# A change to a kernel

A Trainium2 kernel in raw Bass. Each change is traced through the code before it is run; then its result is given, and at the end why.

## The inputs

From the reference program:

~~~python
D_MODEL = 1024
BATCH = 1
SEQ = 256
DEPTH = 2
GRID_W = 64
CTX_LEN = 256
HEAD_DIM = 64
A_HEADS = (D_MODEL // HEAD_DIM) // 2
A_KV_HEADS = 2
A_WIDTH = A_HEADS * HEAD_DIM
B_HEADS = (D_MODEL // HEAD_DIM) // 2
B_WIDTH = B_HEADS * HEAD_DIM
DECAY_LORA = 64
ICLR_LORA = 64
GATE_LORA = 128
C_HEADS = D_MODEL // HEAD_DIM
C_KV_HEADS = 4
C_WIDTH = C_HEADS * HEAD_DIM
WINDOW = 128
Q_BLOCK = 128
D_FF = 2816
N_MOD = 9
ROPE_THETA = 10000.0
EPS = 1e-6
GN_EPS = 64e-5
NEG_BIG = -1e30
A_COLS = A_WIDTH + 2 * A_KV_HEADS * HEAD_DIM
A_SPLITS = (A_WIDTH, A_WIDTH + A_KV_HEADS * HEAD_DIM)
RWKV_COLS = 3 * B_WIDTH + 2 * DECAY_LORA + 2 * ICLR_LORA + GATE_LORA
RWKV_SPLITS = (B_WIDTH, 2 * B_WIDTH, 3 * B_WIDTH, 3 * B_WIDTH + 2 * DECAY_LORA,
               3 * B_WIDTH + 2 * DECAY_LORA + 2 * ICLR_LORA)
EVEN_COLS = A_COLS + RWKV_COLS
ODD_COLS = C_WIDTH + 2 * C_KV_HEADS * HEAD_DIM
ODD_SPLITS = (C_WIDTH, C_WIDTH + C_KV_HEADS * HEAD_DIM)
ATTN_QBLOCK = 128
def setup_inputs(seed=0):
    out = dict(first_inputs(seed))
    for name, value in second_inputs(seed + 1).items():
        if name != "x":
            out[name + "_2"] = value
    return out
def setup_inputs(seed=0):
    import zlib
    import numpy as np
    out = dict(_drawn_inputs(seed))
    spreads = {}
    factors = {'q_gain': 8.0,
     'k_gain': 8.0,
     'rwkv_w2': 4.206,
     'rwkv_k_k': 6.811,
     'rwkv_k_a': 4.948,
     'rwkv_gn_w': 8.0,
     'rwkv_gn_b': 8.0,
     'sink': 8.0,
     'l0_norm_2': 5.519,
     'l0_b_mod_2': 3.897,
     'l0_mla_q_norm_2': 8.0,
     'l0_mla_w_uq_2': 4.408,
     'l0_mla_kv_norm_2': 8.0,
     'l0_mlstm_conv_b_2': 64.0,
     'l0_mlstm_b_i_2': 63.922,
     'l0_mlstm_norm_2': 6.803,
     'l1_norm_2': 3.949,
     'l1_b_mod_2': 4.035,
     'l1_gla_norm_2': 8.0,
     'l1_na_rpb_2': 8.0}
    for name, (base, spread) in spreads.items():
        noise = np.random.default_rng([zlib.crc32(name.encode()), seed]).standard_normal(out[name].shape)
        drawn = base * np.exp(spread * noise) if base else spread * noise
        out[name] = __import__('jax').numpy.asarray(drawn.astype(out[name].dtype))
    for name, factor in factors.items():
        out[name] = (out[name] * factor).astype(out[name].dtype)
    return out
~~~

## The kernel

This version passes the check below. Parts that the changes do not touch are left out, as marked.

~~~python
from contextlib import ExitStack
import numpy as np
import concourse.bass as bass
from concourse import mybir
F32 = mybir.dt.float32
F32R = mybir.dt.float32r
I32 = mybir.dt.int32
ALU = mybir.AluOpType
ACT = mybir.ActivationFunctionType
AX = mybir.AxisListType
P = 128
D = 1024
KT = D // P
TC = 256
T = 2 * TC
TT = T // P
DFF = 2816
FT = DFF // P
GRID_W = 64
HD = 64
# ... lines 21 to 23 left out
RING = 4
# ... lines 25 to 29 left out
CTX, LAT, ALL = (0, TC), (TC, T), (0, T)
# ... lines 31 to 38 left out
TABLES = [("reset", T), ("ident64", HD), ("wmask", 2 * P), ("cosme", TC), ("sinme", TC), ("cosmo", TC), ("sinmo", TC), ("cosmk", TC),
# ... lines 40 to 64 left out
SLAB_AT, N_SLABS = offsets(SLABS)
MULTIPLIED = []
for stage, n in SLABS:
    MULTIPLIED += [(f"ffn_in{stage[-1]}", IN_SLABS), (f"ffn_out{stage[-1]}", OUT_SLABS)] if stage.startswith("ffn") else [(stage, n)]
DONE_AT, _ = offsets(MULTIPLIED)
SPLIT_AT, _ = offsets([(stage, n) for stage, (_, n) in DONE_AT.items()
                       if not stage.startswith(("mods", "mla_up"))])
FIRST_SPLITS = [stage for stage in SPLIT_AT if not stage.startswith("ffn_out")]
def gpsimd_splits(stage):
    return 0 if stage.startswith("ffn_out") else 2 if stage.endswith("_out") else 1
FIRST_AT, _ = offsets([(stage, gpsimd_splits(stage)) for stage in FIRST_SPLITS])
VECTOR_SPLIT_AT, _ = offsets([(stage, n - gpsimd_splits(stage)) for stage, (_, n) in SPLIT_AT.items()])
EARLY = -1
NORMS = [(ALL, 0, KT, 2, 0), (ALL, 3 * KT, 4 * KT, 2, 1), (ALL, 6 * KT, 7 * KT, 4, 2),
         (ALL, 72, 72 + KT, 2, 3), (ALL, 72 + 3 * KT, 72 + 4 * KT, 2, 4), (LAT, 72 + 6 * KT, 72 + 7 * KT, 4, 5),
         (ALL, 144, 144 + KT, 2, 7), (ALL, 168, 168 + KT, 4, 8)]
GAIN_NORMS = [("fgain", 0, 6), ("fn", 4, 9)]
# ... lines 82 to 93 stand in the diff
             ("l1_out", LAT, 168 + 2 * KT)]
# ... lines 95 to 101 stand in the diff
    if which == "odd":
        return [(t, qt) for t in range(8) for qt in (2, 3)]
    if which == "mla":
        return [(t, qt) for t in range(4) for qt in range(TT)]
    return [(t, qt) for t in range(4) for qt in (2, 3)]
def pairs_before(a):
    return sum(len(attention_pairs(which)) for which in ATTENTIONS[:a])
def build(nc, xin, ctx2, condrows, stream_k, stream_f, vecs, consts, tables, small, nabias, out):
    VO, NV = offsets(VECS)
    CO, NCST = offsets(CONSTS)
    TO, _ = offsets(TABLES)
    SO, NS = offsets(SMALL)
    with ExitStack() as ctx:
        def sb(name, shape):
            return ctx.enter_context(nc.sbuf_tensor(name, shape, F32))
        def sem(name):
            return ctx.enter_context(nc.semaphore(name))
        X = sb("residual_stream", [P, KT, T])
        with ExitStack() as shared:
            H_HI = shared.enter_context(nc.sbuf_tensor("input_hi", [P, KT, T], F32R))
            HID = shared.enter_context(nc.sbuf_tensor("hidden_hi_lo", [P, 44, T], F32R))
            shared.enter_context(nc.sbuf_tensor("hidden_work", [P, 6, T], F32))
            H_LO = shared.enter_context(nc.sbuf_tensor("input_lo", [P, KT, T], F32R))
            SPLIT = shared.enter_context(nc.sbuf_tensor("weights_hi_lo", [P, 2, 2, D], F32R))
        H = sb("mixer_io", [P, KT, T])
        BIG = sb("projections", [P, 30, T])
        WORK = sb("work", [P, 28, T])
# ... lines 129 to 140 left out
        banks = ctx.enter_context(nc.psum_tensor("bank", [P, 8, 512], F32))
        pb = [banks[:, i, :] for i in range(8)]
# ... lines 143 to 149 left out
        def C(name, i=0, n=None):
            o, w = CO[name]
            return cst[:, o + i:o + i + (w if n is None else n)]
        def TAB(name, i=0, n=None):
            first = {"cosme": "cosme", "sinme": "cosme", "cosmo": "cosme", "sinmo": "cosme", "cosmk": "cosme",
                     "sinmk": "cosme", "ident64": "reset"}.get(name, name)
            o, w = TO[name][0] - TO[first][0] + 3 * T, TO[name][1]
            return SPARE[:, :, :].rearrange("p a t -> p (a t)")[:, o + i:o + i + (w if n is None else n)]
# ... lines 158 to 160 left out
        def tiles(ap, n=P):
            return ap.rearrange("p (a n) -> p a n", n=n)
        def over(ap, n):
            return ap.unsqueeze(1).to_broadcast([ap.shape[0], n, ap.shape[1]])
        def tok(i):
            return slice(i * P, (i + 1) * P)
# ... lines 167 to 187 left out
        tables_loaded = sem("tables_loaded")
# ... lines 189 to 195 left out
        copied = [sem("tile_copied_by_scalar"), sem("tile_copied_by_vector")]
# ... lines 197 to 202 left out
        heads_ready = sem("heads_ready")
        values_ready = sem("values_by_token_ready")
# ... lines 205 to 209 left out
        turned_copied = sem("transposed_probs_copied")
        mixed = sem("values_mixed")
        mixed_copied = sem("mixed_values_copied")
        mixer_hi, mixer_split = sem("mixer_output_hi_ready"), sem("mixer_output_lo_ready")
        mixer_ready = sem("mixer_output_ready")
# ... lines 215 to 254 left out
        def split_product(pe, out, place, q, x_hi, x_lo, first, last):
            w, weights = slice(q * P, (q + 1) * P), split_place(place)
            pe.matmul(out, weights[:, 0, w], x_hi, start=first, stop=False)
            pe.matmul(out, weights[:, 0, w], x_lo, start=False, stop=False)
            return pe.matmul(out, weights[:, 1, w], x_hi, start=False, stop=last)
# ... lines 260 to 452 left out
        def gain_norm_scalar(act, g, x_ready, x0):
            _, bank, place = GAIN_NORMS[g]
            last_squares(act, LAT, x_ready, x0, None if g else "l0_in")
            root(act, LAT, bank, place)
        def gain_norm_tensor(pe, g):
            sum_squares(pe, LAT, *GAIN_NORMS[g][1:])
        def gain_norm_vector(dve, g):
            gain, bank, place = GAIN_NORMS[g]
            a, b = LAT
            if g == 0:
                first_splits_vector(dve, "l0_in")
            dve.wait_ge(rooted, place + 1)
# ... lines 465 to 480 stand in the diff
                pe.wait_ge(copied[who], linear_copies_before(p, who) - 1)
            first_products(pe, stage, norm, LINEAR_RUNS[p][0][1])
            run = 0
            for r, (steps, cols) in enumerate(LINEAR_RUNS[p]):
# ... lines 485 to 501 stand in the diff
                at = run
                while at < run + steps and at < 4:
                    step(at, None, cols)
                    if beside is not None and at:
                        next(beside, None)
                    at += 1
                turns = 0 if beside is not None else max(0, min(run + steps, n - 2) - at) // 4
# ... lines 509 to 520 left out
        def linear_out(at, i, a, b):
            return BIG[:, at, a:b] if i is None else BIG[:, bass.ds(i * 4 + at, 1), a:b].rearrange("p o t -> p (o t)")
        def linear_scalar(act, p, beside=None):
            stage, n, _ = LINEARS[p]
            n0, p0 = SLAB_AT[stage][0], DONE_AT[stage][0]
            def step(m, i, cols):
                a, b = cols
# ... lines 528 to 535 stand in the diff
            stage, n, _ = LINEARS[p]
            n0, p0, s0 = SLAB_AT[stage][0], DONE_AT[stage][0], SPLIT_AT[stage][0]
            def step(m, i, cols):
# ... lines 539 to 545 stand in the diff
                        dve.tensor_copy(out, pb[m % 4][:, a:b]).then_inc(copied[1], 1)
                    else:
                        dve.tensor_scalar(out, pb[m % 4][:, a:b], linear_scale(p, m), None, ALU.mult).then_inc(copied[1], 1)
            linear_steps(dve, p, step, beside)
        def all_copied(eng, p, who):
            eng.wait_ge(copied[who], linear_copies_before(p + 1, who))
        def add_tile(dve, cols, x, gate, bank, added):
            for s, p, q in segments(cols):
# ... lines 554 to 563 stand in the diff
                    pe.wait_ge(split_ready, i * 4 + (s0 + k - 1))
                    pe.wait_ge(mixer_added, i * 4 + (r * KT + k + 1))
                    for n, kt in enumerate(MIXER_ORDER[r]):
                        if k == 0:
                            pe.wait_ge(mixer_split, r * KT + n + 1)
                        mm = split_product(pe, pb[k][:, a:b], k, kt, OUT_HI[:, kt, a:b], OUT_LO[:, kt, a:b], n == 0,
                                           n == KT - 1)
                    mm.then_inc(slab_done, 1)
        def residual_scalar(act, r):
# ... lines 573 to 583 stand in the diff
                if m >= 3:
                    square_tile(act, (a, b), m - 3, mixer_added, x0)
        def residual_vector(dve, r):
# ... lines 587 to 595 stand in the diff
                    split_lo(dve, m, n0 + m + 2, s0 + m + 3)
# ... lines 597 to 599 left out
        def ffn_loop(eng, f, turn):
            n0, p0, turns = SLAB_AT[f"ffn{f}"][0], DONE_AT[f"ffn_in{f}"][0], FT // 2 - 1
# ... lines 602 to 645 left out
        def ffn_scalar(act, f):
# ... lines 647 to 649 left out
            def turn(i, n, p, t, each, first, last):
                for k in range(4):
# ... lines 652 to 657 left out
                    if k % 2:
                        act.wait_ge(hidden, counted(i, 2 + f * FT + t + j + 1, 2))
                        act.activation(hidden_tile(t + j, i, a, b), HIDDEN[:, j, a:b], ACT.Copy).then_inc(hidden_hi, 1)
# ... lines 661 to 674 left out
        def ffn_vector(dve, f):
# ... lines 676 to 678 left out
            def turn(i, n, p, t, each, first, last):
                for k in range(4):
# ... lines 681 to 690 left out
                    if k % 2:
                        dve.wait_ge(hidden_hi, counted(i, f * FT + t + j + 1, 2))
                        dve.tensor_tensor(hidden_tile(FT + t + j, i, a, b), HIDDEN[:, j, a:b],
                                          hidden_tile(t + j, i, a, b).bitcast(F32), ALU.subtract).then_inc(hidden_split, 1)
# ... lines 695 to 722 left out
        def attention_operands(which, t, b, qt):
# ... lines 724 to 727 left out
            if which == "odd":
                return BIG[rows, t, q], BIG[rows, 8 + t // 4, :], t // 4 * P + HD * b
            if which == "mla":
                return WORK[:, 2 * t + b, q], (EXTRA if b else WORK[:, 8:12, :])[:, t, :], t * P + HD * b
            return BIG[rows, 8 + t, q], BIG[rows, 12 + t, :], t * P + HD * b
# ... lines 733 to 746 stand in the diff
            n = len(pairs)
            pe.wait_ge(heads_ready, a + 1)
            pe.wait_ge(values_ready, a + 1)
            if which == "mla":
                pe.wait_ge(rope_spread, 8)
            for it in range(n + 3):
                if it < n:
                    t, qt = pairs[it]
                    nk = len(key_tiles(which, qt)) * P
                    if it >= 2:
                        pe.wait_ge(probs_ready, u0 + it - 1)
                    for b in range(2):
                        q, k, _ = attention_operands(which, t, b, qt)
                        mm = pe.matmul(pb[2 * (it % 2) + b][:, 0:nk], q, k[:, 0:nk], start=True, stop=True)
                    mm.then_inc(scores_ready, 1)
                u = it - 2
                if 0 <= u < n:
                    pe.wait_ge(probs_scaled, u0 + u + 1)
                    if u >= 1:
# ... lines 766 to 786 stand in the diff
            n = len(pairs)
            if which == "odd":
                dve.wait_ge(tables_loaded, 16 * 2)
            if which == "na":
                dve.wait_ge(nab_loaded, 16)
            for it in range(n + 4):
                if it < n:
                    t, qt = pairs[it]
                    nk = len(key_tiles(which, qt)) * P
                    sc, st = banks[:, 2 * (it % 2):2 * (it % 2) + 2, :], stat[:, it % 2, :, :]
# ... lines 797 to 803 stand in the diff
                        dve.tensor_tensor(sc[:, :, TC:T], sc[:, :, TC:T], bias, ALU.add)
                        dve.drain()
                    ins = dve.tensor_reduce(st[:, 0, :], sc[:, :, 0:nk], AX.X, ALU.max, negate=True)
                    if which == "odd":
# ... lines 808 to 817 left out
                if 0 <= u < n:
                    nk = len(key_tiles(which, pairs[u][1])) * P
                    st = stat[:, u % 2, :, :]
                    dve.wait_ge(probs_ready, u0 + u + 1)
                    if which == "odd":
                        dve.tensor_tensor(st[:, 4, :], st[:, 4, :], st[:, 3, :], ALU.add)
                        dve.drain()
                        if pairs[u][1] == 3:
                            dve.scalar_tensor_tensor(out=st[:, 4, :], in0=st[:, 2, :], scalar=C("padkeys"), in1=st[:, 4, :],
                                                     op0=ALU.mult, op1=ALU.add)
                            dve.drain()
# ... lines 829 to 850 stand in the diff
                    st = stat[:, it % 2, :, :]
                    act.wait_ge(max_ready, u0 + it + 1)
                    if it >= 2:
                        act.wait_ge(probs_turned, u0 + it - 1)
                    if which == "odd":
# ... lines 856 to 862 stand in the diff
                if 0 <= u < n:
                    nk = len(key_tiles(which, pairs[u][1])) * P
# ... lines 865 to 871 stand in the diff
        q_turned, q_rotated, k_turned = sem("query_half_ready"), sem("queries_rotated"), sem("key_half_ready")
# ... lines 873 to 876 left out
        def rotate(dve, jobs, scale, scratch, turned, late=False):
            for i, (x, bank, cos, sin) in enumerate(jobs):
                tmp = scratch[:, i, :]
                dve.scalar_tensor_tensor(out=tmp[:, 0:TC], in0=x[:, TC:T], scalar=scale, in1=cos, op0=ALU.mult,
                                         op1=ALU.mult)
                dve.wait_ge(turned, i + 1)
                dve.scalar_tensor_tensor(out=tmp[:, TC:T], in0=bank[:, TC:T], scalar=scale, in1=sin, op0=ALU.mult,
                                         op1=ALU.mult)
            dve.drain()
            for i, (x, _, _, _) in enumerate(jobs):
                if late:
                    dve.tensor_tensor(x[:, TC:TC + P], scratch[:, i, P:TC], scratch[:, i, TC + P:T], ALU.add)
                else:
                    dve.tensor_tensor(x[:, TC:T], scratch[:, i, 0:TC], scratch[:, i, TC:T], ALU.add)
        def turn_values(pe, src, n, bank0):
            for tt in range(TT):
                for j in range(n):
                    mm = pe.transpose(pb[bank0 + tt][:, j * P:(j + 1) * P], src[:, j, tt * P:(tt + 1) * P], C("ident"))
            return mm
        def even_heads_scalar(act):
# ... lines 897 to 905 left out
            for i in range(5):
                act.activation(pb[i][:, :], WORK[:, 20 + i, :], ACT.Exp, scale=-0.5).then_inc(qk_rooted, 1)
            act.wait_ge(values_turned, 1)
            act.activation(BIG[:, 28, :], pb[5][:, :], ACT.Copy).then_inc(values_ready, 1)
            for n in range(2):
                wkv_decays_scalar(act, n)
        def even_heads_tensor(pe):
# ... lines 913 to 915 left out
            for i in range(5):
                pe.wait_ge(qk_squared, i + 1)
                pe.matmul(pb[i][:, :], C("blk"), WORK[:, 20 + i, :], start=True, stop=True).then_inc(qk_summed, 1)
            for tt in range(TT):
                mm = pe.transpose(pb[5][:, tt * P:(tt + 1) * P], BIG[:, EVEN_Q + 5, tt * P:(tt + 1) * P], C("ident"))
            mm.then_inc(values_turned, 1)
            for i in range(5):
                pe.wait_ge(qk_normed, i + 1)
                pe.matmul(pb[i][:, TC:T], C("rot"), BIG[:, EVEN_Q + i, TC:T], start=True, stop=True).then_inc(qk_turned, 1)
        def even_heads_vector(dve):
            dve.wait_ge(tables_loaded, 16)
# ... lines 927 to 933 left out
            dve.drain()
# ... lines 935 to 961 stand in the diff
            all_copied(act, 2, 1)
# ... lines 963 to 965 left out
            for i, n in enumerate((3, 2)):
# ... lines 967 to 969 left out
                act.activation(pb[6 + i][:, :], WORK[:, 5 + i, :], ACT.Exp, scale=-0.5).then_inc(qk_rooted, 1)
# ... lines 971 to 973 left out
            for h in range(8):
                act.wait_ge(slab_done, UPD + h // 2 + 1)
                act.activation(WORK[:, h, :], pb[h][:, :], ACT.Copy, scale=96 ** -0.5).then_inc(q_copied, 1)
            act.wait_ge(slab_done, UPD + 5)
            for t in range(4):
                act.activation(WORK[0:HD, 8 + t, :], pb[t][0:HD, :], ACT.Copy)
                act.activation(EXTRA[HD:P, t, :], pb[t][HD:P, :], ACT.Copy).then_inc(k_copied, 1)
            act.wait_ge(values_turned, 3)
            for tt in range(TT):
                ins = act.activation(WORK[:, 12 + tt, :], pb[4 + tt][:, :], ACT.Copy)
            ins.then_inc(values_ready, 1)
            act.wait_ge(heads_ready, 3)
            for t in range(4):
                act.activation(WORK[HD:P, 8 + t, :], BIG[HD:P, 29, :], ACT.Copy).then_inc(rope_spread, 1)
        def mla_heads_tensor(pe):
# ... lines 989 to 991 left out
            pe.matmul(pb[5][0:ROWS, :], C("sel_f"), BIG[:, 29, :], start=True, stop=True).then_inc(gates_summed, 1)
# ... lines 993 to 1020 left out
            for h in range(8):
                pe.wait_ge(*((k_copied, h + 1) if h < 4 else (v_copied, h - 3)))
                pe.matmul(pb[h][:, TC:T], C("rotm"), WORK[:, h, TC:T], start=True, stop=True).then_inc(mq_turned, 1)
            pe.wait_ge(mq_rotated, 1)
            pe.matmul(pb[0][:, TC:T], C("rotm"), BIG[:, 29, TC:T], start=True, stop=True).then_inc(mk_turned, 1)
# ... lines 1026 to 1082 left out
        FACTORS = [[WORK[:, 12 + i, :] for i in range(3)], [SPARE[:, i, :] for i in range(3)]]
# ... lines 1084 to 1185 left out
        HALF = [slice(HD * i, HD * i + HD) for i in range(2)]
# ... lines 1187 to 1208 left out
        def wkv_scan_tensor(pe, d):
            for s, c in enumerate(chunk_order(d)):
                if s:
                    st = STATE[(s - 1) % 2]
                    pe.wait_ge(state_ready, NCH * d + s)
                    pairs = [(j, rows, slice(j * HD, (j + 1) * HD)) for j in range(4) for rows in HALF]
# ... lines 1215 to 1230 left out
        def wkv_start_tensor(pe, g):
# ... lines 1232 to 1239 left out
            def within(n):
                al, be, _ = FACTORS[n % 2]
# ... lines 1242 to 1248 left out
            def mixes(n, b):
                al, _, ka = FACTORS[n % 2]
# ... lines 1251 to 1290 left out
        def wkv_levels_tensor(pe, g):
            def square(bank, x, y):
                for i in range(2 * TT):
                    for half in HALF:
                        o = slice(i * HD, (i + 1) * HD)
                        mm = pe.matmul(pb[bank][half, o], x[half, o], y[half, o], start=True, stop=True)
                return mm
# ... lines 1298 to 1316 left out
        def wkv_ends_tensor(pe, g):
# ... lines 1318 to 1332 left out
            for u in range(2):
# ... lines 1334 to 1339 left out
                for tt in range(TT):
                    o = slice(4 * HD + tt * HD, 4 * HD + (tt + 1) * HD)
                    for half, hb in CORNERS:
                        ch = slice(n % 4 * P + hb * HD, n % 4 * P + hb * HD + HD)
# ... lines 1344 to 1698 left out
                ins = dve.tensor_copy(SELROW[:, 4 * d:4 * d + 4, :], along(C("ident", 32 * d, 4)[0:ROWS, :], P))
# ... lines 1700 to 1987 left out
        def gla_tensor(pe):
            pe.wait_ge(mixed_copied, pairs_before(4))
            def pairs(g):
# ... lines 1991 to 2019 left out
            def mix(g):
                early, late = (2, 3) if g < 2 else (3, 2)
# ... lines 2022 to 2044 left out
        def gla_scalar(act):
            def far(g):
# ... lines 2047 to 2050 left out
                act.activation(CTXA2[g % 2], banks[:, 4:6, :], ACT.Copy).then_inc(far_ready, 1)
# ... lines 2052 to 2057 left out
        def gla_vector(dve):
# ... lines 2059 to 2073 left out
            def add_output(g):
# ... lines 2075 to 2077 left out
                if g < 2:
                    dve.tensor_copy(y, tiles(pb[6][:, :], TC)).then_inc(gla_added, 1)
                else:
                    dve.tensor_tensor(y, y, tiles(pb[6][:, :], TC), ALU.add).then_inc(gla_added, 1)
# ... lines 2082 to 2099 left out
        def _(pe):
# ... lines 2101 to 2103 left out
            ffn_tensor(pe, 0)
            pe.wait_ge(consts_loaded, 16 * 2)
# ... lines 2106 to 2112 stand in the diff
            norm_tensor(pe, 2)
            ffn_tensor(pe, 1)
# ... lines 2115 to 2123 stand in the diff
            gain_norm_tensor(pe, 0)
# ... lines 2125 to 2138 stand in the diff
            gain_norm_tensor(pe, 1)
        @block.vector
        def _(dve):
# ... lines 2142 to 2144 left out
            ffn_vector(dve, 0)
            dve.wait_ge(consts_loaded, 16 * 2)
# ... lines 2147 to 2153 stand in the diff
            norm_vector(dve, 2, "ffn_in1")
            ffn_vector(dve, 1)
# ... lines 2156 to 2164 stand in the diff
            gain_norm_vector(dve, 0)
# ... lines 2166 to 2179 stand in the diff
            gain_norm_vector(dve, 1)
        @block.scalar
        def _(act):
            setup_scalar(act)
            inputs_scalar(act)
            norm_scalar(act, 0, "ffn_in0")
            ffn_scalar(act, 0)
# ... lines 2187 to 2193 stand in the diff
            norm_scalar(act, 2, "ffn_in1", mixer_added, 4 + 1)
            ffn_scalar(act, 1)
# ... lines 2196 to 2204 stand in the diff
            gain_norm_scalar(act, 0, ffn_added, 4 + 3 * KT + 1)
            act.wait_ge(ctx2_loaded, 16)
# ... lines 2207 to 2220 stand in the diff
            gain_norm_scalar(act, 1, mixer_added, 4 + 3 * KT + 1)
        def load_table(pool, first, last, stage):
            a, b = TO[first][0], sum(TO[last])
            pool.wait_ge(slab_done, sum(DONE_AT[stage]))
            pool.dma_start(SPARE[:, :, :].rearrange("p a t -> p (a t)")[:, 3 * T:3 * T + b - a], tables[:, a:b])\
                .then_inc(tables_loaded, 16)
        @block.gpsimd
        def _(pool):
# ... lines 2229 to 2243 left out
            pool.wait_ge(mixer_ready, KT)
# ... lines 2245 to 2251 left out
            pool.wait_ge(mod_read, MOD_BATCHES[4][1] - FIRST_MODS)
            pool.dma_start(EXTRA[:, :, :], condrows[:, 1, :]).then_inc(cond_loaded, 16)
# ... lines 2254 to 2260 stand in the diff
            add_squares_gpsimd(pool, NORMS[5][0], NORMS[5][4])
            first_splits_gpsimd(pool, "ffn_in3")
            norm_gpsimd(pool, 5)
            add_squares_gpsimd(pool, LAT, GAIN_NORMS[0][2])
# ... lines 2265 to 2277 left out
        def _(sp):
# ... lines 2279 to 2299 left out
            def load(n, src, i=None):
                if n >= RING:
                    left, count, step = last_read(n - RING)
                    sp.wait_ge(left, count if i is None else i * step + count)
                sp.dma_start(ring[:, n % RING, 0:src.shape[-1]], src).then_inc(slot_full[n % RING], 16)
            row = 0
            for stage, count in SLABS:
# ... lines 2307 to 2313 left out
                turns = (looped - first) // RING
# ... lines 2315 to 2334 left out
def shape_constants():
    p, f = np.arange(P)[:, None], np.arange(P)[None, :]
    c = {"ident": p == f, "blk": p // HD == f // HD, "ident64": p % 64 == np.arange(64)[None, :]}
    rot = np.zeros((P, P))
# ... lines 2339 to 2378 left out
def lay_out(a):
    heads = lambda order: np.concatenate([np.arange(h * HD, h * HD + HD) for h in order])
    even = heads([h for t in range(4) for h in (t, 4 + t)])
    odd = heads([h for q in range(2) for j in range(4) for h in (8 * q + j, 8 * q + 4 + j)])
# ... lines 2383 to 2386 left out
    def square(w):
        slabs_k.append(tiled(w))
# ... lines 2389 to 2409 left out
    square(np.concatenate([w[:, 768:], w[:, even], w[:, 512:768]], 1))
    w = a["even_w_out"][0]
    square(np.concatenate([w[even], w[512:]], 0))
# ... lines 2413 to 2419 stand in the diff
    c = np.arange(a["l0_w_in_2"].shape[1])
    krope, gates = c[640:672], c[2720:2736]
    square(padded(a["l0_w_in_2"], np.concatenate([c[0:640], c[672:2720], c[2736:3760], krope, gates, none(16), krope,
# ... lines 2423 to 2459 left out
    consts, tables = shape_constants()
    tok = lambda x: x[0].T.reshape(KT, P, TC).transpose(1, 0, 2)
# ... lines 2462 to 2487 left out
~~~

## The check

Each version is built for the chip and then run in the instruction-level simulator with its race detector on. The run must end, and the outputs must be finite and agree with the reference within bounds. A version can fail by a data race, a semaphore race, a deadlock, NaN or inf, wrong values, a read of memory that it has not written, or a refusal by the build. The simulator fills memory that was never written with NaN and refuses most reads of bytes that still belong to an earlier tile.

## Change 1, to the kernel above

~~~diff
--- before.py
+++ after.py
@@ -82,12 +82,16 @@
 FFN_BATCHES = (1, 3, 5)
 FFNS = [(ALL, 2 * KT), (ALL, 8 * KT), (ALL, 72 + 2 * KT), (LAT, 72 + 8 * KT)]
 LINEARS = [("even_in", 21, 1), ("odd_in", 12, 4), ("l0_in", 30, 6), ("l1_in", 29, 7)]
-LINEAR_RUNS = [[(13, ALL), (3, ALL), (3, ALL), (2, ALL)], [(8, LAT), (4, ALL)], [(30, ALL)], [(1, ALL), (4, ALL), (4, ALL), (4, LAT), (8, ALL), (8, LAT)]]
+LINEAR_RUNS = [[(13, ALL), (3, ALL), (3, ALL), (2, ALL)], [(4, ALL), (8, LAT)], [(30, ALL)], [(1, ALL), (4, ALL), (4, ALL), (4, LAT), (8, ALL), (8, LAT)]]
 QUERY_PLACES = (0, 1, 8, 9, 10, 11)
 def linear_place(p, m):
     if p == 0:
         return 7 + m
-    return ((m + 28) % 29) if p == 3 else m
+    return (m + 8) % 12 if p == 1 else (m + 28) % 29 if p == 3 else m
+def linear_bank(p, m):
+    return 7 if p == 1 and m >= 4 else m % 4
+def linear_copier(p, m):
+    return 0 if p == 1 and m >= 4 else m % 2
 def linear_scale(p, m):
     return HD ** -0.5 if p == 3 and linear_place(p, m) in QUERY_PLACES else 1.0
 RESIDUALS = [("even_out", ALL, 5 * KT), ("odd_out", LAT, 72 + 5 * KT), ("l0_out", ALL, 144 + 2 * KT),
@@ -95,7 +99,7 @@
 ATTENTIONS = ("even", "odd", "mla", "na")
 MIXER_ORDER = [tuple(range(KT)), tuple(range(KT)), tuple(range(KT)), (4, 5, 6, 7, 0, 1, 2, 3)]
 def linear_copies_before(p, who):
-    return 2 + sum((n + 1 - who) // 2 for _, n, _ in LINEARS[:p])
+    return 2 + sum(linear_copier(q, m) == who for q, (_, n, _) in enumerate(LINEARS[:p]) for m in range(n))
 def attention_pairs(which):
     if which == "even":
         return [(t, qt) for t in range(4) for qt in range(TT)]
@@ -465,16 +469,23 @@
             for kt in range(KT):
                 dve.scalar_tensor_tensor(out=X[:, kt, a:b], in0=X[:, kt, a:b], scalar=V(gain, kt),
                                          in1=pb[bank + 1][:, a:b], op0=ALU.mult, op1=ALU.mult).then_inc(scaled, 1)
-        def linear_tensor(pe, p, between=None):
+        def linear_copied(p, m):
+            who = linear_copier(p, m)
+            return copied[who], linear_copies_before(p, who) + sum(linear_copier(p, k) == who for k in range(m + 1))
+        def linear_tensor(pe, p, between=None, beside=None):
             stage, n, norm = LINEARS[p]
             def product(m, i, cols):
                 a, b = cols
                 c = VECTOR_SPLIT_AT[stage][0] + m
                 pe.wait_ge(split_ready, c if i is None else i * 4 + c)
-                c = linear_copies_before(p, m % 2) - 2 + m // 2 + 1
-                pe.wait_ge(copied[m % 2], c if i is None else i * 2 + c)
+                if linear_bank(p, m) == 7:
+                    if m > 4:
+                        pe.wait_ge(q_rotated, m - 4)
+                else:
+                    c = linear_copies_before(p, m % 2) - 2 + m // 2 + 1
+                    pe.wait_ge(copied[m % 2], c if i is None else i * 2 + c)
                 for kt in range(KT):
-                    mm = split_product(pe, pb[m % 4][:, a:b], EARLY if m == 2 else m, kt, H_HI[:, kt, a:b], H_LO[:, kt, a:b],
+                    mm = split_product(pe, pb[linear_bank(p, m)][:, a:b], EARLY if m == 2 else m, kt, H_HI[:, kt, a:b], H_LO[:, kt, a:b],
                                        kt == 0, kt == KT - 1)
                 mm.then_inc(slab_done, 1)
             for who in range(2):
@@ -485,17 +496,24 @@
                 m = max(run, 2)
                 while m < run + steps and m < 4:
                     product(m, None, cols)
+                    if beside is not None:
+                        next(beside, None)
                     m += 1
-                turns = max(0, run + steps - m) // 4
+                turns = 0 if beside is not None else max(0, run + steps - m) // 4
                 if turns:
                     with pe.Fori(0, turns) as i:
                         for k in range(4):
                             product(m + k, i, cols)
                 for k in range(m + 4 * turns, run + steps):
                     product(k, None, cols)
+                    if beside is not None:
+                        next(beside, None)
                 run += steps
                 if between is not None:
                     between(r)
+            if beside is not None:
+                for _ in beside:
+                    pass
         def linear_steps(eng, p, step, beside=None):
             n, run = LINEARS[p][1], 0
             for steps, cols in LINEAR_RUNS[p]:
@@ -528,8 +546,8 @@
                 act.wait_ge(slab_done, p0 + m + 1 if i is None else i * 4 + (p0 + m + 1))
                 if i is not None or 0 < m < n - 2:
                     split_hi(act, m, n0 + m + 2, D, i, 4)
-                if m % 2 == 0:
-                    act.activation(linear_out(linear_place(p, m), i, a, b), pb[m % 4][:, a:b], ACT.Copy,
+                if linear_copier(p, m) == 0:
+                    act.activation(linear_out(linear_place(p, m), i, a, b), pb[linear_bank(p, m)][:, a:b], ACT.Copy,
                                    scale=linear_scale(p, m)).then_inc(copied[0], 1)
             linear_steps(act, p, step, beside)
         def linear_vector(dve, p, beside=None):
@@ -539,7 +557,7 @@
                 a, b = cols
                 if i is not None or 0 < m < n - 2:
                     split_lo(dve, m, n0 + m + 2, s0 + m + 3 if i is None else i * 4 + (s0 + m + 3))
-                if m % 2:
+                if linear_copier(p, m):
                     dve.wait_ge(slab_done, p0 + m + 1 if i is None else i * 4 + (p0 + m + 1))
                     out = linear_out(linear_place(p, m), i, a, b)
                     if linear_scale(p, m) == 1.0:
@@ -554,10 +572,12 @@
                 ins = dve.scalar_tensor_tensor(out=x[:, p:q], in0=bank[:, p:q], scalar=gate[:, s:s + 1], in1=x[:, p:q],
                                                op0=ALU.mult, op1=ALU.add)
             ins.then_inc(added, 1)
-        OUT_HI, OUT_LO = HID[:, 0:KT, :], HID[:, KT:2 * KT, :]
+        def mixer_output(r):
+            return (BIG if r == 1 else H), *(HID[:, a:a + KT, :] for a in ((28, 36) if r == 1 else (0, KT)))
         def residual_tensor(pe, r):
             stage, (a, b), _ = RESIDUALS[r]
             s0 = VECTOR_SPLIT_AT[stage][0]
+            _, OUT_HI, OUT_LO = mixer_output(r)
             pe.wait_ge(first_ready, FIRST_AT[stage][0] + 2)
             with pe.Fori(0, KT // 4) as i:
                 for k in range(4):
@@ -573,11 +593,12 @@
             stage, (a, b), _ = RESIDUALS[r]
             n0, p0 = SLAB_AT[stage][0], DONE_AT[stage][0]
             x0 = 4 + r * KT + 1
+            OUT, OUT_HI, _ = mixer_output(r)
             for k in range(2):
                 first_split_scalar(act, stage, k)
             for n, kt in enumerate(MIXER_ORDER[r]):
                 act.wait_ge(mixer_ready, r * KT + n + 1)
-                act.activation(OUT_HI[:, kt, a:b], H[:, kt, a:b], ACT.Copy).then_inc(mixer_hi, 1)
+                act.activation(OUT_HI[:, kt, a:b], OUT[:, kt, a:b], ACT.Copy).then_inc(mixer_hi, 1)
             for m in range(2, KT):
                 act.wait_ge(slab_done, p0 + m - 1)
                 split_hi(act, m, n0 + m)
@@ -587,9 +608,10 @@
             stage, cols, gate = RESIDUALS[r]
             a, b = cols
             n0, p0, s0 = SLAB_AT[stage][0], DONE_AT[stage][0], SPLIT_AT[stage][0]
+            OUT, OUT_HI, OUT_LO = mixer_output(r)
             for n, kt in enumerate(MIXER_ORDER[r]):
                 dve.wait_ge(mixer_hi, r * KT + n + 1)
-                dve.tensor_tensor(OUT_LO[:, kt, a:b], H[:, kt, a:b], OUT_HI[:, kt, a:b].bitcast(F32), ALU.subtract)\
+                dve.tensor_tensor(OUT_LO[:, kt, a:b], OUT[:, kt, a:b], OUT_HI[:, kt, a:b].bitcast(F32), ALU.subtract)\
                    .then_inc(mixer_split, 1)
             for m in range(KT):
                 if m + 2 < KT:
@@ -733,14 +755,21 @@
         def attention_values(which, tile, ch):
             if which == "even":
                 return BIG[:, 28, tile * P + ch:tile * P + ch + HD]
+            if which == "odd":
+                return BIG[:, 20 + tile, ch:ch + HD]
             return WORK[:, 12 + tile, ch:ch + HD]
         def key_tiles(which, qt):
             if which == "odd":
                 return (0, 1, 3)
             return (0, 1) if qt < 2 else (0, 1, 2, 3)
         EVEN_Q = 22
-        PROBS = [WORK[:, 24 + 2 * i:26 + 2 * i, :] for i in range(2)]
-        TURNED = [WORK[:, 20 + 2 * i:22 + 2 * i, :] for i in range(2)]
+        ODD_MASK = BIG[:, 24, 0:TC]
+        def attention_probs(which, u):
+            return BIG[:, 12 + u % 2 * 2:14 + u % 2 * 2, :] if which == "odd" else WORK[:, 24 + u % 2 * 2:26 + u % 2 * 2, :]
+        def attention_turned(which, u):
+            return BIG[:, 16 + u % 2 * 2:18 + u % 2 * 2, :] if which == "odd" else WORK[:, 20 + u % 2 * 2:22 + u % 2 * 2, :]
+        def mix_bank(which, u):
+            return pb[6] if which == "odd" else pb[6 + u % 2]
         def attend_tensor(pe, a):
             which, u0 = ATTENTIONS[a], pairs_before(a)
             pairs = attention_pairs(which)
@@ -766,21 +795,24 @@
                         pe.wait_ge(turned_copied, u0 + u)
                     for b in range(2):
                         for i in range(len(key_tiles(which, pairs[u][1]))):
-                            mm = pe.transpose(pb[4 + b][:, tok(i)], PROBS[u % 2][:, b, tok(i)], C("ident"))
+                            mm = pe.transpose(pb[4 + b][:, tok(i)], attention_probs(which, u)[:, b, tok(i)], C("ident"))
                     mm.then_inc(probs_turned, 1)
                 u = it - 3
                 if 0 <= u < n:
                     t, qt = pairs[u]
                     keys = key_tiles(which, qt)
                     pe.wait_ge(turned_copied, u0 + u + 1)
-                    if u >= 2:
+                    if which == "odd" and u >= 1:
+                        pe.wait_ge(mixed_copied, u0 + u)
+                    elif u >= 2:
                         pe.wait_ge(mixed_copied, u0 + u - 1)
                     for i, tile in enumerate(keys):
                         for b in range(2):
                             ch = attention_operands(which, t, b, qt)[2]
-                            mm = pe.matmul(pb[6 + u % 2][HD * b:HD * b + HD, 0:P], attention_values(which, tile, ch),
-                                           TURNED[u % 2][:, b, tok(i)], start=i == 0, stop=i == len(keys) - 1)
+                            mm = pe.matmul(mix_bank(which, u)[HD * b:HD * b + HD, 0:P], attention_values(which, tile, ch),
+                                           attention_turned(which, u)[:, b, tok(i)], start=i == 0, stop=i == len(keys) - 1)
                     mm.then_inc(mixed, 1)
+                yield
         def attend_vector(dve, a):
             which, u0 = ATTENTIONS[a], pairs_before(a)
             pairs = attention_pairs(which)
@@ -797,7 +829,7 @@
                     sink = vec[:, VO["sink"][0] + 8 * (t // 4) + t % 4:][:, 0:5:4]
                     dve.wait_ge(scores_ready, u0 + it + 1)
                     if which == "odd":
-                        dve.tensor_tensor(sc[:, :, TC:nk], sc[:, :, TC:nk], over(TAB("wmask", (qt - 2) * P, P), 2), ALU.add)
+                        dve.tensor_tensor(sc[:, :, TC:nk], sc[:, :, TC:nk], over(ODD_MASK[:, (qt - 2) * P:(qt - 1) * P], 2), ALU.add)
                         dve.drain()
                     if which == "na":
                         bias = WORK[:, 0:8, :].rearrange("p a (b k) -> p (a b) k", k=TC)[:, 2 * it:2 * it + 2, :]
@@ -829,22 +861,26 @@
                     dve.reciprocal(st[:, 1, :], st[:, 4, :])
                     dve.drain()
                     for b in range(2):
-                        probs = PROBS[u % 2][:, b, 0:nk]
+                        probs = attention_probs(which, u)[:, b, 0:nk]
                         ins = dve.tensor_scalar(probs, probs, st[:, 1, b:b + 1], None, ALU.mult)
                     ins.then_inc(probs_scaled, 1)
                 u = it - 4
-                if 0 <= u < n:
+                if 0 <= u < n and which != "odd":
                     t, qt = pairs[u]
                     dve.wait_ge(mixed, u0 + u + 1)
                     dve.tensor_copy(H[:, t + (4 if which == "na" else 0), qt * P:qt * P + P], pb[6 + u % 2][:, 0:P])\
                        .then_inc(mixed_copied, 1)
-            if which == "odd":
-                dve.drain().then_inc(mixer_ready, KT)
+                yield
         def attend_scalar(act, a):
             which, u0 = ATTENTIONS[a], pairs_before(a)
             pairs = attention_pairs(which)
             n = len(pairs)
-            for it in range(n + 2):
+            for it in range(n + 4):
+                u = it - 4
+                if 0 <= u < n and which == "odd":
+                    t, qt = pairs[u]
+                    act.wait_ge(mixed, u0 + u + 1)
+                    act.activation(BIG[:, t, qt * P:qt * P + P], pb[6][:, 0:P], ACT.Copy).then_inc(mixed_copied, 1)
                 if it < n:
                     t, qt = pairs[it]
                     nk = len(key_tiles(which, qt)) * P
@@ -856,7 +892,7 @@
                         first = 0 if qt == 3 else 1
                         act.activation(st[:, 2 + first:4, :], st[:, first:2, :], ACT.Exp)
                     for b in range(2):
-                        ins = act.activation(PROBS[it % 2][:, b, 0:nk], pb[2 * (it % 2) + b][:, 0:nk], ACT.Exp,
+                        ins = act.activation(attention_probs(which, it)[:, b, 0:nk], pb[2 * (it % 2) + b][:, 0:nk], ACT.Exp,
                                              bias=st[:, 0, b:b + 1], accum_out=st[:, 4, b:b + 1])
                     ins.then_inc(probs_ready, 1)
                 u = it - 2
@@ -865,7 +901,8 @@
                     act.wait_ge(probs_turned, u0 + u + 1)
                     if u >= 2:
                         act.wait_ge(mixed, u0 + u - 1)
-                    act.activation(TURNED[u % 2][:, :, 0:nk], banks[:, 4:6, 0:nk], ACT.Copy).then_inc(turned_copied, 1)
+                    act.activation(attention_turned(which, u)[:, :, 0:nk], banks[:, 4:6, 0:nk], ACT.Copy).then_inc(turned_copied, 1)
+                yield
         qk_squared, qk_summed, qk_rooted = sem("head_or_rank_squared"), sem("head_or_rank_squares_summed"), sem("head_or_rank_rms_ready")
         qk_normed, qk_turned = sem("head_or_rank_normed"), sem("head_rotated_half_ready")
         values_turned = sem("values_transposed")
@@ -935,27 +972,82 @@
             rotate(dve, [(BIG[:, EVEN_Q + i, :], pb[i], C("cosa"), C("sina")) for i in range(5)], 1.0, WORK[:, 20:25, :],
                    qk_turned)
             dve.drain().then_inc(heads_ready, 1)
-        def odd_heads_tensor(pe):
-            all_copied(pe, 1, 0)
-            all_copied(pe, 1, 1)
-            for i in range(8):
-                pe.matmul(pb[i][:, TC:T], C("rot"), BIG[:, i, TC:T], start=True, stop=True).then_inc(q_turned, 1)
-            pe.wait_ge(q_rotated, 1)
-            for i in range(2):
-                pe.matmul(pb[i][:, TC:T], C("rot"), BIG[:, 8 + i, TC:T], start=True, stop=True).then_inc(k_turned, 1)
-            turn_values(pe, BIG[:, 10:12, :], 2, 2).then_inc(values_turned, 1)
-        def odd_heads_vector(dve):
-            all_copied(dve, 1, 0)
-            rotate(dve, [(BIG[:, i, :], pb[i], C("cosa"), C("sina")) for i in range(8)], HD ** -0.5, WORK[:, 0:8, :], q_turned)
-            dve.drain().then_inc(q_rotated, 1)
-            rotate(dve, [(BIG[:, 8 + i, :], pb[i], C("cosa"), C("sina")) for i in range(2)], 1.0, WORK[:, 0:2, :], k_turned,
-                   late=True)
-            dve.drain().then_inc(heads_ready, 1)
-        def odd_heads_scalar(act):
-            act.wait_ge(values_turned, 2)
-            for tt in range(TT):
-                ins = act.activation(WORK[:, 12 + tt, 0:2 * P], pb[2 + tt][:, 0:2 * P], ACT.Copy)
-            ins.then_inc(values_ready, 1)
+        def odd_beside_tensor(pe):
+            attention = attend_tensor(pe, 1)
+            yield
+            yield
+            for s in range(8):
+                if s:
+                    next(attention)
+                else:
+                    for m in range(4):
+                        pe.wait_ge(*linear_copied(1, m))
+                    for i in range(2):
+                        pe.matmul(pb[4][:, i * TC:(i + 1) * TC], C("rot"), BIG[:, 8 + i, TC:T], start=True, stop=True)\
+                          .then_inc(k_turned, 1)
+                    for i, tt in enumerate((0, 1, 3)):
+                        for j in range(2):
+                            o = i % 2 * TC + j * P
+                            mm = pe.transpose(pb[5 + i // 2][:, o:o + P], BIG[:, 10 + j, tt * P:(tt + 1) * P], C("ident"))
+                    mm.then_inc(values_turned, 1)
+                pe.wait_ge(*linear_copied(1, 4 + s))
+                pe.matmul(pb[7][:, 0:TC], C("rot"), BIG[:, s, TC:T], start=True, stop=True).then_inc(q_turned, 1)
+                if s:
+                    next(attention)
+                yield
+            pe.wait_ge(q_rotated, 8)
+            yield from attention
+        def odd_beside_vector(dve):
+            attention = attend_vector(dve, 1)
+            def rotate_key(i):
+                x, tmp = BIG[:, 8 + i, :], BIG[:, 26 + i, :]
+                dve.wait_ge(*linear_copied(1, i))
+                dve.scalar_tensor_tensor(out=tmp[:, 0:P], in0=x[:, TC + P:T], scalar=1.0, in1=C("cosa")[:, P:TC],
+                                         op0=ALU.mult, op1=ALU.mult)
+                dve.wait_ge(k_turned, 2)
+                dve.scalar_tensor_tensor(out=tmp[:, P:TC], in0=pb[4][:, i * TC + P:(i + 1) * TC], scalar=1.0,
+                                         in1=C("sina")[:, P:TC], op0=ALU.mult, op1=ALU.mult)
+                dve.drain()
+                dve.tensor_tensor(x[:, TC:TC + P], tmp[:, 0:P], tmp[:, P:TC], ALU.add)
+            def rotate_query(s):
+                x, tmp = BIG[:, s, TC:T], BIG[:, 25 + s % 2, :]
+                dve.wait_ge(*linear_copied(1, 4 + s))
+                dve.scalar_tensor_tensor(out=tmp[:, 0:TC], in0=x, scalar=HD ** -0.5, in1=C("cosa"), op0=ALU.mult,
+                                         op1=ALU.mult)
+                dve.wait_ge(q_turned, s + 1)
+                dve.scalar_tensor_tensor(out=tmp[:, TC:T], in0=pb[7][:, 0:TC], scalar=HD ** -0.5, in1=C("sina"),
+                                         op0=ALU.mult, op1=ALU.mult)
+                dve.drain()
+                dve.tensor_tensor(x, tmp[:, 0:TC], tmp[:, TC:T], ALU.add).then_inc(q_rotated, 1)
+            for _ in range(3):
+                yield
+            for s in range(8):
+                if s:
+                    next(attention)
+                else:
+                    for i in range(2):
+                        rotate_key(i)
+                    dve.drain().then_inc(heads_ready, 1)
+                rotate_query(s)
+                if s:
+                    next(attention)
+                yield
+            yield from attention
+        def odd_beside_scalar(act):
+            attention = attend_scalar(act, 1)
+            for _ in range(3):
+                yield
+            for s in range(8):
+                if s:
+                    next(attention)
+                    next(attention)
+                else:
+                    act.wait_ge(values_turned, 2)
+                    act.activation(BIG[:, 20:22, 0:TC], tiles(pb[5][:, :], TC), ACT.Copy)
+                    act.activation(BIG[:, 23, 0:TC], pb[6][:, 0:TC], ACT.Copy).then_inc(values_ready, 1)
+                yield
+            yield from attention
+            act.drain().then_inc(mixer_ready, KT)
         UP0, UPD = SLAB_AT["mla_up"][0], DONE_AT["mla_up"][0]
         def mla_heads_scalar(act):
             act.preload_act_table_set(LN_EXP)
@@ -2106,7 +2198,8 @@
             norm_tensor(pe, 1)
             linear_tensor(pe, 0, lambda r: wkv_ahead_tensor(pe, r))
             even_heads_tensor(pe)
-            attend_tensor(pe, 0)
+            for _ in attend_tensor(pe, 0):
+                pass
             wkv_tensor(pe)
             wkv_readout_tensor(pe)
             residual_tensor(pe, 0)
@@ -2115,9 +2208,7 @@
             norm_tensor(pe, 3)
             ffn_tensor(pe, 2)
             norm_tensor(pe, 4)
-            linear_tensor(pe, 1)
-            odd_heads_tensor(pe)
-            attend_tensor(pe, 1)
+            linear_tensor(pe, 1, beside=odd_beside_tensor(pe))
             residual_tensor(pe, 1)
             norm_tensor(pe, 5)
             ffn_tensor(pe, 3)
@@ -2125,14 +2216,16 @@
             norm_tensor(pe, 6)
             linear_tensor(pe, 2)
             mla_heads_tensor(pe)
-            attend_tensor(pe, 2)
+            for _ in attend_tensor(pe, 2):
+                pass
             mlstm_tensor(pe)
             readout_tensor(pe, 0)
             residual_tensor(pe, 2)
             norm_tensor(pe, 7)
             linear_tensor(pe, 3, lambda r: gla_gates_tensor(pe) if r == 1 else None)
             na_heads_tensor(pe)
-            attend_tensor(pe, 3)
+            for _ in attend_tensor(pe, 3):
+                pass
             gla_tensor(pe)
             readout_tensor(pe, 1)
             residual_tensor(pe, 3)
@@ -2147,7 +2240,8 @@
             norm_vector(dve, 1, "even_in")
             linear_vector(dve, 0, wkv_ahead_vector(dve))
             even_heads_vector(dve)
-            attend_vector(dve, 0)
+            for _ in attend_vector(dve, 0):
+                pass
             wkv_vector(dve)
             wkv_readout_vector(dve)
             residual_vector(dve, 0)
@@ -2156,9 +2250,7 @@
             norm_vector(dve, 3, "ffn_in2")
             ffn_vector(dve, 2)
             norm_vector(dve, 4, "odd_in")
-            linear_vector(dve, 1)
-            odd_heads_vector(dve)
-            attend_vector(dve, 1)
+            linear_vector(dve, 1, odd_beside_vector(dve))
             residual_vector(dve, 1)
             norm_vector(dve, 5, "ffn_in3")
             ffn_vector(dve, 3)
@@ -2166,14 +2258,16 @@
             norm_vector(dve, 6, "l0_in")
             linear_vector(dve, 2)
             mla_heads_vector(dve)
-            attend_vector(dve, 2)
+            for _ in attend_vector(dve, 2):
+                pass
             mlstm_vector(dve)
             readout_vector(dve, 0)
             residual_vector(dve, 2)
             norm_vector(dve, 7, "l1_in")
             linear_vector(dve, 3, gla_ahead_vector(dve))
             na_heads_vector(dve)
-            attend_vector(dve, 3)
+            for _ in attend_vector(dve, 3):
+                pass
             gla_vector(dve)
             readout_vector(dve, 1)
             residual_vector(dve, 3)
@@ -2187,7 +2281,8 @@
             norm_scalar(act, 1, "even_in", ffn_added, 4 + 1)
             linear_scalar(act, 0, wkv_ahead_scalar(act))
             even_heads_scalar(act)
-            attend_scalar(act, 0)
+            for _ in attend_scalar(act, 0):
+                pass
             wkv_scalar(act)
             wkv_readout_scalar(act)
             residual_scalar(act, 0)
@@ -2196,9 +2291,7 @@
             norm_scalar(act, 3, "ffn_in2", ffn_added, 4 + KT + 1)
             ffn_scalar(act, 2)
             norm_scalar(act, 4, "odd_in", ffn_added, 4 + 2 * KT + 1)
-            linear_scalar(act, 1)
-            odd_heads_scalar(act)
-            attend_scalar(act, 1)
+            linear_scalar(act, 1, odd_beside_scalar(act))
             residual_scalar(act, 1)
             norm_scalar(act, 5, "ffn_in3", mixer_added, 4 + KT + 1)
             ffn_scalar(act, 3)
@@ -2207,14 +2300,16 @@
             norm_scalar(act, 6, "l0_in", scaled, GAIN_NORMS[0][2] * KT + 1)
             linear_scalar(act, 2)
             mla_heads_scalar(act)
-            attend_scalar(act, 2)
+            for _ in attend_scalar(act, 2):
+                pass
             mlstm_scalar(act)
             readout_scalar(act, 0)
             residual_scalar(act, 2)
             norm_scalar(act, 7, "l1_in", mixer_added, 4 + 2 * KT + 1)
             linear_scalar(act, 3, gla_ahead_scalar(act))
             na_heads_scalar(act)
-            attend_scalar(act, 3)
+            for _ in attend_scalar(act, 3):
+                pass
             gla_scalar(act)
             readout_scalar(act, 1)
             residual_scalar(act, 3)
@@ -2254,7 +2349,7 @@
             add_squares_gpsimd(pool, NORMS[4][0], NORMS[4][4])
             first_splits_gpsimd(pool, "odd_in")
             norm_gpsimd(pool, 4)
-            load_table(pool, "wmask", "wmask", "odd_in")
+            pool.dma_start(ODD_MASK, tables[:, TO["wmask"][0]:sum(TO["wmask"])]).then_inc(tables_loaded, 16)
             first_splits_gpsimd(pool, "odd_out")
             pool.wait_ge(scaled, 5 * KT)
             pool.dma_start(X[:, :, 0:TC], ctx2).then_inc(ctx2_loaded, 16)
@@ -2413,7 +2508,7 @@
     ffn(1, a["ffn_in"][0, 1], a["ffn_out"][0, 1])
     ffn(2, a["ffn_in"][1, 0], a["ffn_out"][1, 0])
     w = a["odd_w_in"][0]
-    square(np.concatenate([w[:, odd], w[:, 1024:]], 1))
+    square(np.concatenate([w[:, 1024:], w[:, odd]], 1))
     square(a["odd_w_out"][0][odd])
     ffn(3, a["ffn_in"][1, 1], a["ffn_out"][1, 1])
     none = lambda n: np.full(n, -1)
~~~

### Trace

**Step 1. The hunks in order.**
- `LINEAR_RUNS[1]` becomes `[(4, ALL), (8, LAT)]`. `linear_place` rotates by 8, and `linear_bank` and `linear_copier` are new (bank 7 and scalar for m >= 4).
- `linear_copies_before` counts by copier.
- `linear_tensor` gets `beside` and a `q_rotated` wait, and the helper `linear_copied` is added before it.
- `linear_scalar` and `linear_vector` use the new helpers.
- `mixer_output(1)` becomes BIG[0:8], with hi and lo in HID[28:36] and HID[36:44].
- Odd attention moves to BIG: values 20-23, mask 24, probs 12-15, turned 16-19. It mixes in bank 6, and scalar copies the mix.
- The attends become generators, and three `odd_beside_*` generators replace `odd_heads_*`.
- The call sites change. The pool loads the mask straight into BIG[24], and the weight columns become K, V, then Q.

**Step 2. Memory map.** The `shared` block is closed before H, BIG and WORK are made. In tiles of T, H lies on H_HI, BIG on HID[0:30], WORK[0:14] on HID[30:44], WORK[14:20] on hidden_work and WORK[20:28] on H_LO. Can attention beside the projection overwrite its input? H_HI and H_LO stay live until product 11. Probs, turned, values, mask, scratch (25-27) and outputs all sit in BIG[0:28], so neither is touched. HID[28:44] is BIG[28:30] plus WORK[0:14], which is disjoint from OUT in BIG[0:8].

**Step 3. Projection order and counts.** Weight columns are now 512 of K and V, then 1024 of Q. `(m + 8) % 12` sends m=0..3 to BIG 8..11 and m=4..11 to BIG 0..7, which matches. With n=12, scalar makes 2 + 8 = 10 copies and vector makes 2. `linear_copied` gives base+1 and base+2 for m=0 and 2, base+3+s for m=4+s on scalar, and +1 and +2 on vector. The helper at p=0 still gives 11 and 10, so later stages start from consistent bases.

**Step 4. Generator alignment.** Tensor calls `next` after products 2, 3, 4, and two bare yields put s=0 after m=4. In the visible part of `linear_steps`, scalar and vector call `next` after steps 1, 2, 3, and three yields also put s=0 at m=4. The tail of `linear_steps` is left out. Stages 0 and 3 already pass `beside` generators through it, and one `next` per step is the reading used below.

**Step 5. Bank 7.** Product s=0 writes `pb[7][:, TC:T]`, scalar copies it, tensor waits `linear_copied(1, 4+s)`, then writes the rotated half into columns 0:TC. Does `start=True` there destroy the product? The Trainium skill's PSUM page says it clears written bits, not data, and the copy is finished anyway. Vector reads the half after `q_turned >= s+1`, drains, adds and increments `q_rotated`. Product m=5 waits `q_rotated >= 1`, and m=11 waits 7. Both readers are therefore done before each overwrite.

**Step 6. s=0, keys and values.** Tensor waits for all four copies and then writes two key halves side by side in bank 4; neither accumulates. V tiles 0 and 1 fill bank 5, and tile 3 takes bank 6 columns 0:256. Vector waits `k_turned >= 2`. Scalar waits `values_turned >= 2` and writes BIG 20, 21 and 23. `key_tiles` is (0, 1, 3), so tile 22, never written here, is never read. Rotated keys land at columns TC:TC+P, and scores read `k[:, 0:384]`. Heads_ready comes from a drain and reaches 2.

**Step 7. Is each query rotated before its scores?** Step s runs iterations 2s-2 and 2s-1, both of t=s-1. The product before them waited `q_rotated >= s`. The last pair, t=7, follows `q_rotated >= 8`. Order holds for first, middle and last.

**Step 8. Attention slots.** Scores use banks 0-3, which the linear copies freed in step 6. Transposes use banks 4 and 5: vector's read of 4 precedes `heads_ready`, scalar's read of 5 precedes `values_ready`. Mix u>=1 in the single bank 6 waits `mixed_copied >= u0+u`, so copy u-1 is done; mix 0 follows `values_ready`. Probs reuse is held by `probs_turned`, turned reuse by `mixed >= u0+u-1`. Scalar writes BIG[t] slice qt only after `mixed`, hence after the scores that read that slice.

**Step 9. Can the three queues lock?** Take s=3. Tensor: product 7, iteration 4, rotate 3, iteration 5. Scalar: copy 7, iterations 4 and 5. Vector: split, iteration 4, rotate 3, iteration 5.
- Tensor's iteration 4 mixes u=1 and needs `mixed_copied` for u=0. Scalar does that first in its iteration 4, after copy 7, and it needs `mixed` 0 from tensor's iteration 3.
- Scalar's exp of iteration 5 needs vector's max 5, after rotate 3, after tensor's rotation, after copy 7.
- Product 8 needs `q_rotated >= 4` from that rotate and slab 8, split in step 6.

All edges run backwards in time. At the end scalar copies u=15 at iteration 19, tensor having mixed it at 18.

**Step 10. Scratch.** Do key and query scratch collide? Keys use 26 and 27, queries 25 and 26 alternately. The drain that raises `heads_ready` precedes query 1's use of 26, and each rotate drains between its products and its add. The VectorE page warns that same-engine reads can be stale without a wait; the drains stand there.

**Step 11. Mask load.** The old `load_table` waited for all of odd_in; that wait goes. BIG[24] was HID[24], read by ffn2's products. The pool issues the DMA after `add_squares_gpsimd` and `norm_gpsimd(pool, 4)`, whose bodies are left out; sums of squares over the updated stream come after the output products that read HID. The wait 16*2 on `tables_loaded` is still the second load. The 256 columns match `ODD_MASK`.

**Step 12. Lost wait before `first_splits_gpsimd(pool, "odd_out")`.** Could it overwrite weights still being multiplied? Its body is left out. Its partner `first_split_scalar` runs in `residual_scalar`, after scalar has waited for every odd_in product and finished attention. A low part needs that high part first, so an early start by the pool shows no printed hazard.

**Step 13. Residual.** Scalar's drain raises `mixer_ready` by 8, the former amount. Hi and lo use OUT in BIG, LAT columns only, exactly those attention wrote. Later products into banks 0-3 follow `mixer_split`, so all attention reads there are over. The vector copy now skipped for odd loses only its `mixed` wait; `stat` reuse remains covered by `probs_ready`.

**Step 14. Weighing.** No fault follows from the printed lines. The riskiest new access is bank 7, shared by product, copy, rotation and vector read; it is closed by `pe.wait_ge(q_rotated, m - 4)` with `linear_copied`. The remaining doubt lies in unseen norm scratch, the pool helpers and the tail of `linear_steps`. The forecast is a pass.

Verdict before the run: it passes the check (chance of passing: 79 in 100).

### Result

The version passed the check.

## Why change 1 passed

A near version failed with a data race:

~~~text
PsumBankConflict: PSUM bank conflict (core 0): DVE READ(bank) and the earlier PE WRITE(bank) both use PSUM bank 4, partitions 0-31, and nothing orders them: the earlier instruction is PE instruction #9844 and engine DVE is only synchronized with PE instructions through #9843.
Prior Instruction I-7219 :  PE Matmult out=[dt.float32@bank_set+2304:[[4096, 128], [1, 256]]] in=[dt.float32@projections_set+4864:[[15360, 128], [1, 256]], dt.float32@constants_set+256:[[4225, 128], [1, 128]]] start_tensor_calc=True stop_tensor_calc=True tile_size=(128, 128) tile_position=(0, 0)  update:S[key_half_ready]++1
[cut]
~~~

From that version to this one:

~~~diff
--- before.py
+++ after.py
@@ -480,5 +480,6 @@
                 pe.wait_ge(split_ready, c if i is None else i * 4 + c)
                 if linear_bank(p, m) == 7:
-                    pe.wait_ge(q_rotated, m - 4)
+                    if m > 4:
+                        pe.wait_ge(q_rotated, m - 4)
                 else:
                     c = linear_copies_before(p, m % 2) - 2 + m // 2 + 1
@@ -1004,5 +1005,5 @@
                 dve.scalar_tensor_tensor(out=tmp[:, 0:P], in0=x[:, TC + P:T], scalar=1.0, in1=C("cosa")[:, P:TC],
                                          op0=ALU.mult, op1=ALU.mult)
-                dve.wait_ge(k_turned, i + 1)
+                dve.wait_ge(k_turned, 2)
                 dve.scalar_tensor_tensor(out=tmp[:, P:TC], in0=pb[4][:, i * TC + P:(i + 1) * TC], scalar=1.0,
                                          in1=C("sina")[:, P:TC], op0=ALU.mult, op1=ALU.mult)
~~~

The change is easiest to break at step s=0, where both rotated key halves share PSUM bank 4. The tensor engine writes `pb[4][:, i * TC:(i + 1) * TC]` for i=0 and 1, and vector reads the last 128 columns of each range in `rotate_key`. The columns are disjoint, but the rule goes by bank: the Trainium skill's PSUM page says a TensorE write and a VectorE read in one bank and quadrant collide even at different addresses.

In this version `dve.wait_ge(k_turned, 2)` makes even key 0's read wait for both matmuls.

The near version waited `k_turned` for `i + 1`, so key 0 read after one increment. Its message shows this. The unordered write goes to `bank_set+2304`, which is 4·512 + 256, the second half of bank 4. It reads `projections_set+4864`, 9·512 + 256, which is BIG tile 9, the second key. Vector was synchronized through #9843, and the write is #9844. The message names the write and the bank; the vector instruction is cut off, but key 0's read of bank 4 is the likely partner.

Bank 7 keeps its order through `linear_copied` and `q_rotated`, and bank 6 through `values_ready` before mix 0 and `mixed_copied` after it.

On a chip. No chip run of this version is shown, and a pass in the simulator leaves that open.

The trace in hindsight. The forecast was right. Step 6 holds the deciding fact, "Vector waits `k_turned >= 2`" beside two key halves "side by side in bank 4". It does not say that a wait of 1 would let vector read one half while the other is written, and step 14 names bank 7 as the riskiest access instead. The step numbers recount correctly: 10 scalar and 2 vector copies, `base+3+s`, iterations 2s-2 and 2s-1, and 19 against 18 at the end. Steps 4, 11 and 12 rested on left-out lines: the tail of `linear_steps`, the pool helpers and `first_splits_gpsimd`. The pass settles those doubts for the simulator run.

To carry over. When a change packs two tensor-engine results into one PSUM bank and quadrant, check that the first reader on another engine waits for the last write to that bank, not only for the columns it reads, or that the later write waits for that reader.
